# A change to a kernel

A Trainium2 kernel in raw Bass. Each change is traced through the code before it is run; then its result is given, and at the end why.

## The inputs

From the reference program:

~~~python
D_MODEL = 2048
BATCH = 1
SEQ = 512
DEPTH = 1
DEC_BATCH = 8
DEC_SEQ = 8
PAST_LEN = 1024
PAGE_SIZE = 128
HEAD_DIM = 128
POOL_WINDOWS = (2, 4, 8, 16)
POOL_GROUPS = len(POOL_WINDOWS)
POOL_GROUP_WIDTH = D_MODEL // 16
POOL_WIDTH = POOL_GROUPS * POOL_GROUP_WIDTH
POOL_STATE = max(POOL_WINDOWS) - 1
FOX_HEADS = D_MODEL // 256
FOX_WIDTH = FOX_HEADS * HEAD_DIM
MEM_HEADS = 4
MEM_WIDTH = MEM_HEADS * HEAD_DIM
N_MEM = 256
N_BRANCH = 3
IN_COLS = POOL_WIDTH + 3 * FOX_WIDTH + FOX_HEADS + MEM_WIDTH + N_BRANCH * D_MODEL
Q_BLOCK = 128
FORGET_BIAS = 3.0
PEER_HEADS = 8
PEER_N_KEYS = 128
PEER_N_EXPERTS = PEER_N_KEYS * PEER_N_KEYS
PEER_KEY_DIM = 256
PEER_HALF = PEER_KEY_DIM // 2
PEER_TOPK = 16
PEER_BLOCK = 128
RMS_EPS = 1e-6
kernel_name = "pool_fox_mem_peer_hybrid_step"
F32 = jnp.float32
~~~

The reference program's inputs, by name, type and shape:

~~~text
x_prompt: float32 [1, 512, 2048]
x_sample: float32 [8, 8, 2048]
cache_k: float32 [1, 80, 128, 8, 128]
cache_v: float32 [1, 80, 128, 8, 128]
cache_logf: float32 [1, 80, 128, 8]
state_pool: float32 [1, 8, 15, 512]
cache_mem_k: float32 [1, 8, 256, 4, 128]
cache_mem_v: float32 [1, 8, 256, 4, 128]
page_table: int32 [8, 8]
mem_prompt: float32 [1, 256, 2048]
norm_mix_g: float32 [1, 2048]
w_in: float32 [1, 2048, 10248]
b_f: float32 [1, 8]
pool_w: float32 [1, 4, 128, 128]
pool_scale: float32 [1, 512]
mem_norm_g: float32 [1, 2048]
w_mem_k: float32 [1, 2048, 512]
w_mem_v: float32 [1, 2048, 512]
w_up_pool: float32 [1, 512, 2048]
w_up_fox: float32 [1, 1024, 2048]
w_up_mem: float32 [1, 512, 2048]
w_out: float32 [1, 2048, 2048]
norm_ffn_g: float32 [1, 2048]
w_peer_q: float32 [1, 2048, 2048]
peer_subkeys: float32 [1, 8, 2, 128, 128]
peer_u: float32 [1, 16384, 2048]
peer_v: float32 [1, 16384, 2048]
norm_final_g: float32 [2048]
~~~

## The kernel

This version passes the check below. Parts that the changes do not touch are left out, as marked.

~~~python
import numpy as np
from contextlib import ExitStack
import concourse.bass as bass
from concourse import mybir
F32, F32R, I32, U32 = mybir.dt.float32, mybir.dt.float32r, mybir.dt.int32, mybir.dt.uint32
ACT, ALU, AX = mybir.ActivationFunctionType, mybir.AluOpType, mybir.AxisListType
D = 2048
P = 128
KC = D // P
T_P, T_S = 512, 64
T = T_P + T_S
DB, DT = 8, 8
FOX, MEM, HD = 8, 4, 128
N_MEM = 256
PAGES, PAGE = 8, 128
# ... lines 16 to 18 left out
SCALE = float(HD) ** -0.5
EPS = 1e-6
NEG = -1e30
# ... lines 22 to 29 left out
COLS, ROWS = [ND, 0, P, 2 * P], [P, P, P, ND - 2 * P]
# ... lines 31 to 34 left out
RING_K, RING_V = 6, 5
BASE = 16512
O_IDENT, O_SMALL, O_MKT, O_MVTOK, O_GB, O_ATT, O_Z, O_R1 = 0, 512, 1536, 5632, 9728, 17920, 27168, 103200
O_X1 = O_ATT
O_CAUS, O_LF, O_CP, O_CS, O_CNT = O_ATT, O_ATT + 512, O_ATT + 2816, O_ATT + 4864, O_ATT + 8992
O_R2, O_W = O_R1 + KC * T * 4, O_R1 + 2 * KC * T * 4
O_R1T, O_R2T, O_ZT = O_R1 + KC * TB * 4, O_R2 + KC * TB * 4, O_Z + NZ * TB * 4
def build(nc, a):
    ctx = ExitStack()
    def at(name, shape, dtype, offset):
        return nc.alloc_sbuf_tensor_at(name, shape, dtype, offset=BASE + offset)
    live = []
    def sem(name):
        live.append(nc.alloc_semaphore(name=name))
        return live[-1]
# ... lines 50 to 53 left out
    with ctx:
# ... lines 55 to 74 left out
        tps = ctx.enter_context(nc.psum_tensor("tps", [P, 4, 512], F32))
# ... lines 76 to 82 left out
        def hi_half(act, q, j):
            act.wait_ge(q["loaded"][j % 4], 16 * (j // 4 + 1))
            nc.scalar.activation(w_hi[:, j % 4, :], raw[:, j % 4, :], ACT.Copy).then_inc(q["hi"], 1)
        def lo_half(dve, q, j):
            dve.wait_ge(q["hi"], j + 1)
            nc.vector.tensor_tensor(w_lo[:, j % 4, :], raw[:, j % 4, :], w_hi[:, j % 4, :].bitcast(F32), ALU.subtract).then_inc(q["lo"], 1)
        def multiply_half(pe, q, par, h, x_hi, x_lo, cn, out, before=None):
            for c in range(8):
# ... lines 91 to 93 left out
                dst, first, last_c = out(cc)
# ... lines 95 to 100 left out
        def norm_transposed(tag, n_blk, rows, cols, g_in, x_of, load, x_hi, x_lo, stat, xn, beside=None, ahead=None, then_load=None):
# ... lines 102 to 105 left out
            with nc.Block() as block:
# ... lines 107 to 109 left out
                def _(sp):
                    if load:
                        sp.dma_start(x_of(0), load(0)).then_inc(s_x[0], 16)
                    sp.dma_start(g_row[:], g_in.rearrange("(o d) -> o d", o=1).to_broadcast([P, D])).then_inc(s_g, 16)
                    if tag == "mem":
                        for dst, name in ((ident[:], "ident"), (pool_scale, "pool_scale"), (b_f, "b_f")):
                            sp.dma_start(dst, a[name]).then_inc(s_g, 16)
# ... lines 117 to 126 left out
                def _(act):
# ... lines 128 to 137 left out
                    for b in range(n_blk):
                        if b + 1 < n_blk:
                            squares(b + 1)
                        for g in range(4):
                            act.wait_ge(s_tp, 4 * b + g + 1)
                            nc.scalar.activation(x_hi[:, 4 * g:4 * g + 4, cols[b]:cols[b] + rows[b]],
                                                 tps[:, g, 0:4 * rows[b]].rearrange("p (c t) -> p c t", c=4),
                                                 ACT.Copy).then_inc(s_hi, 1)
                @block.vector
                def _(dve):
# ... lines 148 to 159 left out
                    for b in range(n_blk):
                        if b + 1 < n_blk:
                            norm(b + 1)
                        for g in range(4):
                            dve.wait_ge(s_hi, 4 * b + g + 1)
                            nc.vector.tensor_tensor(x_lo[:, 4 * g:4 * g + 4, cols[b]:cols[b] + rows[b]],
                                                    tps[:, g, 0:4 * rows[b]].rearrange("p (c t) -> p c t", c=4),
                                                    x_hi[:, 4 * g:4 * g + 4, cols[b]:cols[b] + rows[b]].bitcast(F32),
                                                    ALU.subtract).then_inc(s_lo, 1)
# ... lines 169 to 206 left out
        def mix_ahead(sp):
            sp.dma_start(xb[:, 0, :], a["x"][0:P, :]).then_inc(s_xl[0], 16)
            sp.dma_start(g_mix[:], a["norm_mix_g"].rearrange("(o d) -> o d", o=1).to_broadcast([P, D])).then_inc(s_gx, 16)
# ... lines 210 to 217 left out
        with nc.Block() as block:
# ... lines 219 to 234 left out
            def _(act):
# ... lines 236 to 245 left out
                def hi_out(b):
                    n, c0 = X_ROWS[b], X_AT[b] - P
                    for g in range(4):
                        act.wait_ge(s_tp, 4 * b + g + 1)
                        dst = x_hi[:, 4 * g:4 * g + 4, c0:c0 + n] if b else x_first[:, 4 * g:4 * g + 4, :]
                        nc.scalar.activation(dst, tps[:, g, 0:4 * n].rearrange("p (c t) -> p c t", c=4), ACT.Copy).then_inc(s_xh, 1)
                def drain_mem(n):
                    act.wait_ge(q["mm"], 2 * n + 2)
                    nc.scalar.activation(mkv_t[:, n, :], acc[:, n % 2, 0, 0:N_MEM], ACT.Copy).then_inc(q["act"], 1)
# ... lines 255 to 272 left out
            def _(dve):
# ... lines 274 to 284 left out
                def lo_out(b):
                    n, c0 = X_ROWS[b], X_AT[b] - P
                    for g in range(4):
                        dve.wait_ge(s_xh, 4 * b + g + 1)
                        nc.vector.tensor_tensor(x_lo[:, 4 * g:4 * g + 4, c0:c0 + n], tps[:, g, 0:4 * n].rearrange("p (c t) -> p c t", c=4),
                                                x_hi[:, 4 * g:4 * g + 4, c0:c0 + n].bitcast(F32), ALU.subtract).then_inc(s_xlo, 1)
# ... lines 291 to 335 left out
        c_p = at("c_p", [FOX, T_P], F32, O_CP)
# ... lines 337 to 384 left out
        s_adr, s_pc, s_ac, s_xf, s_ini, s_park, s_ut = (sem(f"first_{x}") for x in ("drained", "pool_consts", "att_consts", "x_loaded", "ones", "mem_parked", "u_tail"))
# ... lines 386 to 420 left out
        with nc.Block() as block:
# ... lines 422 to 431 left out
            def _(pool):
# ... lines 433 to 435 left out
                pool.dma_start(neg_first[:], a["negsel_p"]).then_inc(s_ac, 16)
# ... lines 437 to 446 left out
                pool.dma_start(g_ffn[:], a["norm_ffn_g"].rearrange("(o d) -> o d", o=1).to_broadcast([P, D])).then_inc(s_late, 16)
# ... lines 448 to 452 left out
            def _(act):
                def drain(i):
                    name, n = A_STRIPES[i]
                    act.wait_ge(s_used, 2 * i + 2)
                    if name == "w_z":
                        dst = k_first[:, n - K0, :] if K0 <= n < V0 else z_first[:, n, :]
                        nc.scalar.activation(dst, ring4(i), ACT.Copy).then_inc(s_adr, 1)
# ... lines 460 to 464 left out
                def power():
                    act.wait_ge(s_fa, 1)
                    nc.scalar.activation(lf2[:], lf2[:], ACT.Exp, scale=-1.0).then_inc(s_fa, 1)
# ... lines 468 to 471 left out
                def copy_v():
                    for g in range(2):
                        act.wait_ge(s_vt, g + 1)
                        nc.scalar.activation(v_first[:, g * 512:(g + 1) * 512], tps[:, 2 + g, :], ACT.Copy).then_inc(s_vc, 1)
                def copy_turned(p):
                    nk = 1 if UNITS0[p][0] == "fox" else 2
# ... lines 478 to 480 left out
                    nc.scalar.activation(pt_f[:, p % 2, 0:nk, :], tps[:, 2, 0:nk * P].rearrange("p (c t) -> p c t", c=nk), ACT.Copy).then_inc(S0["copied"], 1)
                def exps(p):
                    nk = P if UNITS0[p][0] == "fox" else N_MEM
# ... lines 484 to 505 left out
                def drain_out(n):
# ... lines 507 to 509 left out
                    nc.scalar.activation(mo_f[:, n % 2, :], ring4(n, 1), ACT.Copy).then_inc(s_od, 1)
# ... lines 511 to 523 left out
                for g in range(4):
                    act.wait_ge(s_h0t, g + 1)
                    nc.scalar.activation(h_first_t[:, 4 * g:4 * g + 4, :], tps[:, g, :].rearrange("p (c t) -> p c t", c=4), ACT.Copy).then_inc(s_h0c, 1)
                def copy_scores(h):
# ... lines 528 to 530 left out
                    nc.scalar.activation(sc_first[:, h].rearrange("p l k -> p (l k)"), tps[:, h % 2, 0:2 * NKEY], ACT.Copy).then_inc(s_cop, 1)
                for n in range(KC):
                    act.wait_ge(s_used, 2 * (Q_A + n) + 2)
                    nc.scalar.activation(q_first[:, n, :], ring4(n, 1), ACT.Copy).then_inc(s_qd, 1)
# ... lines 535 to 538 left out
            def _(dve):
# ... lines 540 to 547 left out
                def windows(g, w):
                    src, sh, lo = fa, 1, 1
                    while sh < w:
                        dst = fb if src is not fb else fc
# ... lines 552 to 554 left out
                def less_self(g):
# ... lines 556 to 561 left out
                    nc.vector.scalar_tensor_tensor(out=pooled[:, 16:P], in0=src[:, 32:PW0], scalar=1.0 / w, in1=u[:, 16:P],
                                                   op0=ALU.mult, op1=ALU.subtract).then_inc(s_pd, 1)
# ... lines 564 to 578 left out
                nc.vector.tensor_tensor(logf[:, 0:P], lf1[:], lf2[:], ALU.subtract).then_inc(s_fv, 1)
                dve.wait_ge(s_fv, 3)
                dve.wait_ge(s_ini, 1)
                nc.vector.tensor_tensor_scan(c_p[:, 0:P], ones_f[:], logf[:, 0:P], 0.0, ALU.mult, ALU.add).then_inc(s_cp, 1)
                for g in range(4):
                    scaled(g)
                def negmax(p):
                    nk = P if UNITS0[p][0] == "fox" else N_MEM
                    dve.wait_ge(S0["logits"], p + 1)
                    nc.vector.reduce_max(stat_f[:, p % 2:p % 2 + 1], tps[:, p % 2, 0:nk], AX.X).then_inc(S0["max"], 1)
                    dve.wait_ge(S0["max"], p + 1)
                    nc.vector.tensor_scalar(nmax_f[:, p % 2:p % 2 + 1], stat_f[:, p % 2:p % 2 + 1], -SCALE, None, ALU.mult).then_inc(S0["negmax"], 1)
                def normalise(p):
                    nk = P if UNITS0[p][0] == "fox" else N_MEM
# ... lines 593 to 595 left out
                    w = probs_f[:, p % 2, 0:nk]
# ... lines 597 to 620 left out
                for n in range(KC):
                    dve.wait_ge(s_otp, n + 1)
                    dst = x1_first[:, n * P:(n + 1) * P]
                    nc.vector.tensor_tensor(dst, tps[:, 2 + n % 2, 0:P], dst, ALU.add).then_inc(s_oadd, 1)
# ... lines 625 to 643 left out
            def _(pe):
                def one(i, x, out, before=None):
                    for h in range(2):
                        j = 2 * i + h
                        pe.wait_ge(s_al[j % 8], 16 * (j // 8 + 1))
                        for c in range(8):
# ... lines 650 to 652 left out
                            dst, first, last_c = out(cc)
                            last = nc.tensor.matmul(dst, w_a[:, j % 8, c * P:(c + 1) * P], x[:, cc, :], start=(cc == first), stop=(cc == last_c))
# ... lines 655 to 665 left out
                def turn(p):
                    nk = 1 if UNITS0[p][0] == "fox" else 2
# ... lines 668 to 672 left out
                    for k in range(nk):
                        last = nc.tensor.transpose(tps[:, 2, k * P:(k + 1) * P], probs_f[:, p % 2, k * P:(k + 1) * P], ident[:])
                    last.then_inc(S0["turned"], 1)
                def logits(p):
                    kind, h = UNITS0[p]
                    bank = tps[:, p % 2, :]
# ... lines 679 to 683 left out
                    if kind == "fox":
                        nc.tensor.matmul(bank[:, 0:P], z_first[:, Q0 + h, :], k_first[:, h, :], start=True, stop=False)
                        nc.tensor.matmul(bank[:, 0:P], neg_first[:, h, :], c_p[:, 0:P], start=False, stop=False)
                        last = nc.tensor.matmul(bank[:, 0:P], ident[:], causal[:], start=False, stop=True)
                    else:
                        last = nc.tensor.matmul(bank[:, 0:N_MEM], z_first[:, QM0 + h, :], mk_t[:, h, :], start=True, stop=True)
# ... lines 690 to 778 left out
        ones8 = then("ones8", [FOX, T_P], F32)
# ... lines 780 to 782 left out
        c_s = at("c_s", [DB * FOX, PAGES * PAGE + DT], F32, O_CS)
        zero = at("zero", [P, 512], F32, O_W + 33792)
        gate_out = [at("gate_out0", [P, TB], F32, O_Z + F0 * TB * 4), at("gate_out1", [P, TB], F32, O_W + 33792)]
        pages = at("pages", [DB * FOX, PAGES], I32, O_SMALL + 768)
# ... lines 787 to 837 left out
        with nc.Block() as block:
# ... lines 839 to 844 left out
            def _(pool):
# ... lines 846 to 851 left out
                for b in range(DB):
                    pool.dma_start(pages[b * FOX:(b + 1) * FOX, :], by_sample[b:b + 1, :].to_broadcast([FOX, PAGES])).then_inc(s_pgl, 16)
# ... lines 854 to 856 left out
                for k in range(8):
                    pool.dma_start(cells[k], zero[:].unsqueeze(1).to_broadcast([P, N_EXPERTS * ND // (8 * P * 512), 512])).then_inc(s_z1, 16)
# ... lines 859 to 861 left out
                for j in range(PAGES):
                    pool.indirect_dma_start(c_s[:, j * PAGE:(j + 1) * PAGE], None, a["cache_logf"],
# ... lines 864 to 867 left out
                for g in range(4):
                    nc.gpsimd.tensor_copy(st_new[:, g, :, 0:STATE - DT], st_buf[:, g, :, DT:STATE])
                    last = nc.gpsimd.tensor_copy(st_new[:, g, :, STATE - DT:STATE],
# ... lines 871 to 879 left out
                for b in range(DB):
                    pool.dma_start(c_s[b * FOX:(b + 1) * FOX, PAGES * PAGE:],
                                   logf[:, T_P + b * DT:T_P + (b + 1) * DT]).then_inc(s_pln, 16)
# ... lines 883 to 890 left out
                pool.wait_ge(s_lfg, 16 * PAGES)
# ... lines 892 to 894 left out
            def _(act):
                def drain(n):
                    act.wait_ge(q1["mm"], 2 * n + 2)
                    src = acc[:, n % 2, 0, 0:TB]
                    if n < NZ:
                        nc.scalar.activation(z[:, stripe_of(n), :], src, ACT.Copy).then_inc(q1["act"], 1)
# ... lines 901 to 915 left out
                def power():
                    act.wait_ge(s_fa, 1)
                    nc.scalar.activation(lt2[:], lt2[:], ACT.Exp, scale=-1.0).then_inc(s_fa, 1)
# ... lines 919 to 936 left out
            def _(dve):
# ... lines 938 to 950 left out
                def windows(g, w):
                    src, sh, lo = source[g]
                    while sh < w:
                        dst = ub if src is not ub else uc
                        s3 = src[:, PW:].rearrange("p (b c) -> p b c", b=DB)
                        d3 = dst[:, PW:].rearrange("p (b c) -> p b c", b=DB)
                        nc.vector.tensor_tensor(dst[:, lo + sh - 1:PW], src[:, lo + sh - 1:PW], src[:, lo - 1:PW - sh], ALU.add)
                        link(nc.vector.tensor_tensor(d3[:, :, lo + sh:SW], s3[:, :, lo + sh:SW], s3[:, :, lo:SW - sh], ALU.add))
                        src, lo, sh = dst, lo + sh, 2 * sh
                    source[g] = (src, sh, lo)
                def less_self(g):
# ... lines 962 to 965 left out
                    nc.vector.scalar_tensor_tensor(out=pooled[:, 0:TPB], in0=src[:, 16:PW], scalar=1.0 / w, in1=u[:, 0:TPB],
                                                   op0=ALU.mult, op1=ALU.subtract)
                    nc.vector.scalar_tensor_tensor(out=pooled[:, TPB:TB].rearrange("p (b t) -> p b t", b=DB),
                                                   in0=src[:, PW:].rearrange("p (b c) -> p b c", b=DB)[:, :, 16:SW],
                                                   scalar=1.0 / w, in1=u[:, TPB:TB].rearrange("p (b t) -> p b t", b=DB),
                                                   op0=ALU.mult, op1=ALU.subtract).then_inc(s_pd, 1)
# ... lines 972 to 983 left out
                def sigmoid_log():
                    dve.wait_ge(s_fa, 3)
                    dve.wait_ge(s_fv, 2)
                    nc.vector.tensor_tensor(logf[:, P:T], lt1[:], lt2[:], ALU.subtract).then_inc(s_fv, 1)
                def summed():
                    dve.wait_ge(s_fv, 3)
                    dve.wait_ge(s_init, 1)
                    nc.vector.tensor_tensor_scan(c_p[:], ones8[:], logf[:, 0:T_P], 0.0, ALU.mult, ALU.add)
# ... lines 992 to 994 left out
                def candidates():
                    one, two = top_f[:, :, 0, :], top_f[:, :, 1, :]
                    nc.vector.tensor_tensor(cand_f[:, :, 0:16], one[:, :, 0:1].to_broadcast([P, PH, 16]), two, ALU.add)
                    nc.vector.tensor_tensor(cand_f[:, :, 16:72].rearrange("p b (x y) -> p b x y", x=7), one[:, :, 1:8].unsqueeze(3).to_broadcast([P, PH, 7, 8]),
                                            two[:, :, 0:8].unsqueeze(2).to_broadcast([P, PH, 7, 8]), ALU.add)
                    pick(nc.vector.tensor_tensor(cand_f[:, :, 72:80], one[:, :, 8:16], two[:, :, 0:1].to_broadcast([P, PH, 8]), ALU.add))
                def choose(h):
                    pick(sixteen(dve, pick, [(cand_f[:, h, :], rest_cf[:, h % 2, :], best_f[:, h, :], sel_f0[:, h, :])]))
                def shift():
                    nc.vector.tensor_tensor(ebest_f[:], best_f[:], best_f[:, :, 0:1].to_broadcast([P, PH, PTOP]), ALU.subtract).then_inc(s_eb, 1)
                def unpack():
# ... lines 1006 to 1015 left out
                    nc.vector.tensor_tensor(steps_f[:, :, 1:PTOP], tidx_ff[:, :, 0, 1:PTOP], tidx_ff[:, :, 0, 0:PTOP - 1], ALU.subtract)
                    pick(nc.vector.tensor_tensor(sel_bf[:], sel_f0[:], mask_bf[:], ALU.bitwise_and))
                    pick(nc.vector.tensor_copy(sel_ff[:, 1], sel_bf[:]))
                def look_up(side):
                    flat = onehot_f[:].rearrange("p b k x -> p (b k) x")
                    pick(nc.vector.tensor_tensor(flat, sel_ff[:, side].rearrange("p b k -> p (b k)").unsqueeze(2).to_broadcast([P, PH * PTOP, PTOP]),
                                                 (iota_f if side else from_f)[:].unsqueeze(1).to_broadcast([P, PH * PTOP, PTOP]),
                                                 ALU.is_equal if side else ALU.is_ge))
                    pick(nc.vector.tensor_tensor(onehot_f[:], onehot_f[:], (tidx_ff[:, :, 1, :] if side else steps_f[:]).unsqueeze(2).to_broadcast([P, PH, PTOP, PTOP]), ALU.mult))
# ... lines 1025 to 1028 left out
                def weigh():
# ... lines 1030 to 1032 left out
                    pick(nc.vector.tensor_tensor(gate_first[:].rearrange("p (h k) -> p h k", h=PH), ebest_f[:], esum_f[:, 1, :].unsqueeze(2).to_broadcast([P, PH, PTOP]), ALU.mult))
# ... lines 1034 to 1068 left out
            def _(pe):
# ... lines 1070 to 1072 left out
                        if h == 0 and not (isinstance(i, int) and 2 * i + s < 2):
                            pe.wait_ge(q1["act"], 2 * i + s - 1)
                        multiply_half(pe, q1, s % 2, h, x_hi, x_lo, TB, lambda cc: (acc[:, s % 2, 0, 0:TB], 0, KC - 1))
                def mixed(g):
                    pe.wait_ge(s_pd, g + 1)
                    if g == 0:
                        pe.wait_ge(s_pc, 16)
                    nc.tensor.matmul(tps[:, g, 0:TB], pool_w[:, g, :], pooled2[g % 2][:], start=True, stop=True).then_inc(s_ym, 1)
                mix_after = {5: 0, 6: 1, 8: 2, 9: 3}
                for n in range(17):
                    one(n // 2, n % 2)
                    if n in mix_after:
                        mixed(mix_after[n])
                with pe.Fori(8, NS1 // 2) as i:
# ... lines 1087 to 1094 stand in the diff
        O_K = O_R2 + 4 * FOX * HD * 4
        ones = at("ones", [DB * FOX, PAGES * PAGE + DT], F32, O_K + RING_K * 4096)
        k_ring = at("k_ring", [P, RING_K, 1024], F32, O_K)
        s_kl = [sem(f"k_page_loaded{k}") for k in range(RING_K)]
# ... lines 1099 to 1110 stand in the diff
                    page = sp.value_load(pt[0:1, j % 2 * PAGES + j // 2:j % 2 * PAGES + j // 2 + 1], min_val=0, max_val=N_PHYS - 1)
                    sp.dma_start(k_ring[:, j, :], a["cache_k"][bass.ds(page * P, P), :]).then_inc(s_kl[j], 16)
                for k in range(2):
# ... lines 1114 to 1132 stand in the diff
                    r = 64 if n >= 6 else P
                    if n >= 4:
                        pe.wait_ge(s_vtc, n - 3)
                    for k in range(4):
                        c0 = (n // 2) * P
                        last = nc.tensor.transpose(tps[0:r, n % 4, k * P:(k + 1) * P], z[:, V0 + 4 * (n % 2) + k, c0:c0 + r], ident[:])
                    last.then_inc(s_vtp, 1)
        recycle(keep=s_kl)
        v_ring = at("v_ring", [P, RING_V, 1024], F32, O_Z + V0 * TB * 4)
        place = [O_K + RING_K * 4096]
        probs_p = then("probs_prompt", [P, 3, T_P], F32)
        probs_s = then("probs_sample", [P, PAGES * PAGE + T_S], F32)
        pt_p = then("probs_t_prompt", [P, 2, 4, P], F32)
        pt_s = then("probs_t_sample", [P, 9, P + 32], F32)
# ... lines 1147 to 1155 left out
        PAIRS, QUADS = DB // 2, DB // 4
# ... lines 1157 to 1160 left out
        def keys(c, n):
            kind, _, i = units[c][n]
            return {"fox": (i + 1) * P, "mem": N_MEM, "sfox": PAGES * PAGE + T_S, "smem": N_MEM}[kind]
# ... lines 1164 to 1167 left out
        k_items = {u: [(u, b, k) for k in (*range(PAGES), -1) for b in range(2)] if u < PAIRS else [(u, b, 0) for b in range(4)] for u in range(NS)}
# ... lines 1169 to 1204 left out
        def parts_of(c, n):
            nk = keys(c, n)
            return [(bank[:, 0:min(512, nk - 512 * j)], 512 * j) for j, bank in
                    enumerate([p_logits[n % 2]] if c == "p" else s_logits) if nk > 512 * j]
        def probs_of(c, n):
            return probs_p[:, n % 3, :] if c == "p" else probs_s[:]
        def source(item, which, eng):
            u, b, k = item
            if u < PAIRS:
                row = (2 * u + b) * PAGES + k
# ... lines 1215 to 1218 left out
        with nc.Block() as block:
            @block.sync
            def _(sp):
                for item, j in page_no.items():
                    if j < RING_K:
                        continue
                    sp.wait_ge(s_ku, j - RING_K + 1)
                    sp.dma_start(k_ring[:, j % RING_K, :], source(item, "k", sp)).then_inc(s_kl[j % RING_K], 16)
            @block.gpsimd
            def _(pool):
                def place_q(u):
                    nb, nh, q0, dst = (2, FOX, Q0, qz) if u < PAIRS else (4, MEM, QM0, qzm)
                    if u not in (0, PAIRS):
                        pool.wait_ge(S["s"]["logits"], u)
                    for b in range(nb):
                        c0 = TPB + ((u if u < PAIRS else u - PAIRS) * nb + b) * DT
                        last = nc.gpsimd.tensor_copy(dst[:, b, :].rearrange("p (h c) -> p h c", h=nh)[:, :, 0:DT], z[:, q0:q0 + nh, c0:c0 + DT])
# ... lines 1236 to 1252 left out
            def _(dve):
                def negmax(c, n):
# ... lines 1255 to 1269 left out
                    nc.vector.tensor_scalar(nmax[c][:, n % 2:n % 2 + 1], stat[c][:, n % 2, m:m + 1], -SCALE, None, ALU.mult).then_inc(q["negmax"], 1)
# ... lines 1271 to 1308 left out
            def _(act):
                def exps(c, n):
# ... lines 1311 to 1317 left out
                    for j, (src, k0) in enumerate(parts_of(c, n)):
                        ins = nc.scalar.activation(probs_of(c, n)[:, k0:k0 + src.shape[1]], src, ACT.Exp,
                                                   bias=nmax[c][:, n % 2:n % 2 + 1], scale=SCALE,
                                                   accum_out=rsum[c][:, n % 2, j:j + 1])
                    ins.then_inc(q["exps"], 1)
                def copy_turned(c, n, g):
# ... lines 1324 to 1329 left out
                    dst = pt_p[:, n % 2] if c == "p" else pt_s[:]
                    nch = min(4, chunks(c, n) - 4 * g)
                    rows = min(P, keys(c, n) - 4 * g * P)
                    nc.scalar.activation(dst[0:rows, 4 * g:4 * g + nch, 0:P], tbank[0:rows, 0:nch * P].rearrange("p (c t) -> p c t", c=nch),
                                         ACT.Copy).then_inc(s_tc, 1)
                def place_result(u):
# ... lines 1336 to 1338 left out
                    t0 = TPB + g * nb * DT
                    for b in range(nb):
                        if kind == "sfox":
                            src = tbank[:, b * 256:(b + 1) * 256].rearrange("p (h x) -> p h x", h=FOX)[:, :, 0:DT]
                            last = nc.scalar.activation(b_t[:, c:c + nh, t0 + b * DT:t0 + (b + 1) * DT], src, ACT.Copy)
                        else:
                            for h in range(MEM):
                                r0 = h * P + b * 32 + h * DT
                                last = nc.scalar.activation(b_t[:, c + h, t0 + b * DT:t0 + (b + 1) * DT], tbank[:, r0:r0 + DT], ACT.Copy)
# ... lines 1348 to 1355 left out
                    early, late = turns_of(p)
                    copies(early)
                    if p < NP:
                        exps("p", p)
                    copies(late)
                    if p + 1 in soft_at:
                        exps("s", soft_at[p + 1])
            @block.tensor
            def _(pe):
                def make_logits(n):
                    kind, h, i = units["p"][n]
                    bank = p_logits[n % 2]
                    if n >= 2:
                        pe.wait_ge(S["p"]["exps"], n - 1)
# ... lines 1370 to 1376 stand in the diff
                    else:
                        last = nc.tensor.matmul(bank[:, 0:N_MEM], z[:, QM0 + h, (i - 1) * P:i * P], mk_t[:, h, :], start=True, stop=True)
                    last.then_inc(S["p"]["logits"], 1)
                def keys_item(item):
                    u, b, k = item
                    if item == k_items[u][0]:
                        pe.wait_ge(s_qz, u + 1)
                        pe.wait_ge(S["s"]["exps"], u)
                    j = page_no[item]
                    pe.wait_ge(s_kl[j % RING_K], 16 * (j // RING_K + 1))
                    for hh in range(MEM):
                        last = nc.tensor.matmul(s_logits[0][b * 32:(b + 1) * 32, 0:N_MEM], qzm[:, b, hh * 32:(hh + 1) * 32],
                                                k_ring[:, j % RING_K, hh * N_MEM:(hh + 1) * N_MEM],
                                                start=(hh == 0), stop=(hh == MEM - 1), tile_position=(0, b * 32))
# ... lines 1391 to 1394 left out
                QUAD_HEADS = [4 * g + r for r in range(4) for g in range(2)]
                def q_of(b, hh):
                    c0 = 160 * (hh // 4) + 32 * (hh % 4)
                    return qz[:, b, c0:c0 + 32]
                def keys_pair(u, k):
                    if k == 0:
                        pe.wait_ge(s_qz, u + 1)
                        if u:
                            pe.wait_ge(S["s"]["exps"], u)
                    if k < 0:
                        for b in range(2):
                            for g in range(2):
                                r0, half = b * 64 + 32 * g, slice(32 * g, 32 * g + 32)
# ... lines 1408 to 1414 stand in the diff
                                r0 = b * 64 + 32 * (hh // 4)
                                last = nc.tensor.matmul(s_logits[2][r0:r0 + 32, 0:T_S], q_of(b, hh), z[:, K0 + hh, TPB:TB], start=False,
                                                        stop=(hh % 4 == 3), tile_position=(0, r0))
                        last.then_inc(S["s"]["logits"], 1)
                        return
                    if k % 4 == 0:
                        for b in range(2):
# ... lines 1422 to 1428 stand in the diff
                    for hh in QUAD_HEADS:
                        for b, j in enumerate(slots):
                            r0 = b * 64 + 32 * (hh // 4)
                            last = nc.tensor.matmul(s_logits[k // 4][r0:r0 + 32, (k % 4) * P:(k % 4 + 1) * P],
                                                    q_of(b, hh), k_ring[:, j % RING_K, hh * P:(hh + 1) * P],
                                                    start=False, stop=(k % 4 == 3 and hh % 4 == 3), tile_position=(0, r0))
                            if hh == FOX - 1:
                                last.then_inc(s_ku, 1)
                def turn(c, n, g):
                    pe.wait_ge(S[c]["probs"], n + 1)
                    if place_of[(c, n, g)]:
                        pe.wait_ge(s_tc, place_of[(c, n, g)])
                    for k in range(4 * g, min(4 * g + 4, chunks(c, n))):
                        w = min(P, keys(c, n) - k * P)
# ... lines 1443 to 1456 left out
                def values_item(item):
# ... lines 1458 to 1467 left out
                    if u >= PAIRS:
                        for c in range(2):
                            last = nc.tensor.matmul(s_out[b * 32:(b + 1) * 32, :], pt_s[:, c, b * 32:(b + 1) * 32],
                                                    v_ring[:, j % RING_V, c * 512:(c + 1) * 512], start=(c == 0), stop=(c == 1),
                                                    tile_position=(0, b * 32))
# ... lines 1473 to 1477 left out
                    for hh in range(FOX):
                        r0, q0, c0 = b * 64 + hh * DT, 32 * (hh % 4), (2 * b + hh // 4) * HD
                        if k >= 0:
                            l_, r_ = pt_s[:, k, r0:r0 + 32], v_ring[:, j % RING_V, hh * HD:(hh + 1) * HD]
                        else:
                            l_, r_ = pt_s[0:64, PAGES, r0:r0 + 32], v_tok[0:64, 3, hh * HD:(hh + 1) * HD]
                        last = nc.tensor.matmul(s_out[q0:q0 + 32, c0:c0 + HD], l_, r_, start=(b == 0 and k == 0 and hh < 4),
                                                stop=(done and hh == FOX - 1), tile_position=(0, q0), skip_group_check=True)
# ... lines 1486 to 1522 left out
        g_in = at("g_in", [P, 2, 3, TB], F32, O_GB)
        tmp = at("merge_tmp", [P, 2, TB], F32, O_GB + 24 * TB)
# ... lines 1525 to 1547 left out
        with nc.Block() as block:
# ... lines 1549 to 1574 left out
            def _(act):
                def branches(g):
                    nc.scalar.activation(bt_hi[:, 4 * g:4 * g + 4, :], b_t[:, 4 * g:4 * g + 4, :], ACT.Copy).then_inc(s_bh, 1)
                def merge_hi(n):
                    act.wait_ge(s_mrd, n + 1)
                    act.wait_ge(s_bl, 4)
                    nc.scalar.activation(m_hi[:, n, :], merged[:], ACT.Copy).then_inc(s_mh, 1)
# ... lines 1582 to 1593 left out
                for n in range(KC):
# ... lines 1595 to 1597 left out
                    nc.scalar.activation(mo[:, n % 2, :], acc[:, n % 2, 0, 0:TB], ACT.Copy).then_inc(q4["act"], 1)
# ... lines 1599 to 1601 left out
            def _(dve):
                def branches(g):
                    dve.wait_ge(s_bh, g + 1)
                    nc.vector.tensor_tensor(bt_lo[:, 4 * g:4 * g + 4, :], b_t[:, 4 * g:4 * g + 4, :],
                                            bt_hi[:, 4 * g:4 * g + 4, :].bitcast(F32), ALU.subtract).then_inc(s_bl, 1)
# ... lines 1607 to 1619 left out
                def merge_lo(n):
                    dve.wait_ge(s_mh, n + 1)
                    nc.vector.tensor_tensor(m_lo[:, n, :], merged[:], m_hi[:, n, :].bitcast(F32), ALU.subtract).then_inc(s_ml, 1)
                def added(n):
# ... lines 1624 to 1626 left out
                    dst = x1[:, 0:3, n * P:(n + 1) * P]
                    nc.vector.tensor_tensor(dst, tps[:, n % 2, 0:3 * P].rearrange("p (b t) -> p b t", b=3), dst, ALU.add)
                    dst = x1[0:ROWS[3], 3, n * P:(n + 1) * P]
                    nc.vector.tensor_tensor(dst, tps[0:ROWS[3], n % 2, 3 * P:4 * P], dst, ALU.add).then_inc(s_oa, 1)
# ... lines 1631 to 1701 left out
        def split_hi(act, i, s, q):
            for h in range(2):
# ... lines 1704 to 1706 left out
                nc.scalar.activation(slot(j)[0], raw[:, j % 4, :], ACT.Copy).then_inc(q["hi"], 1)
        def split_lo(dve, i, s, q):
            for h in range(2):
# ... lines 1710 to 1712 left out
                nc.vector.tensor_tensor(lo, raw[:, j % 4, :], hi.bitcast(F32), ALU.subtract).then_inc(q["lo"], 1)
# ... lines 1714 to 1720 left out
        def first_halves(sp, name, q, behind=None, halves=0):
# ... lines 1722 to 1778 left out
        rows_at = [O_R1T, O_R2T, O_GB, O_T, O_ZT]
# ... lines 1780 to 1830 left out
        with nc.Block() as block:
# ... lines 1832 to 1888 left out
            def _(act):
                def drain_q(s, n):
# ... lines 1891 to 1894 left out
                    nc.scalar.activation(qp[:, n % 2, :], acc[:, s % 2, 0, 0:TB], ACT.Copy).then_inc(q6["act"], 1)
# ... lines 1896 to 1903 left out
                def copy_scores(h):
# ... lines 1905 to 1908 left out
                    for g in range(2):
                        act.wait_ge(s_sco, 2 * h + g + 1)
                        nc.scalar.activation(sc[:, 2 * g:2 * g + 2].rearrange("p b l k -> p (b l k)"), acc[:, g, 1, :], ACT.Copy).then_inc(s_cop, 1)
# ... lines 1912 to 1932 left out
            def _(dve):
# ... lines 1934 to 1937 left out
                def candidates():
                    one, two = top[:, :, 0, :], top[:, :, 1, :]
                    nc.vector.tensor_tensor(cand[:, :, 0:16], one[:, :, 0:1].to_broadcast([P, NB, 16]), two, ALU.add)
                    nc.vector.tensor_tensor(cand[:, :, 16:72].rearrange("p b (x y) -> p b x y", x=7), one[:, :, 1:8].unsqueeze(3).to_broadcast([P, NB, 7, 8]),
                                            two[:, :, 0:8].unsqueeze(2).to_broadcast([P, NB, 7, 8]), ALU.add)
# ... lines 1943 to 1945 left out
                def shift():
                    nc.vector.tensor_tensor(ebest[:], best[:], best[:, :, 0:1].to_broadcast([P, NB, PTOP]), ALU.subtract).then_inc(s_eb, 1)
# ... lines 1948 to 2113 left out
        with nc.Block() as block:
            @block.sync
            def _(sp):
# ... lines 2117 to 2125 left out
                sp.dma_start(g_row[:], a["norm_final_g"].rearrange("(o d) -> o d", o=1).to_broadcast([P, D])).then_inc(s_g3, 16)
# ... lines 2127 to 2193 left out
            def round_tile(act, tile, par, dst):
                act.wait_ge(s_hm, tile + 1)
                nc.scalar.activation(dst, hf[:, par:par + 1, :], ACT.Copy).then_inc(s_hh, 1)
# ... lines 2197 to 2207 left out
            def _(dve):
                def rest(tile, par, dst, hi):
                    dve.wait_ge(s_hh, tile + 1)
                    nc.vector.tensor_tensor(dst, hf[:, par:par + 1, :], hi.bitcast(F32), ALU.subtract).then_inc(s_hl, 1)
# ... lines 2212 to 2216 left out
                def after(i, s, par, j, build):
# ... lines 2218 to 2225 left out
                    for h in range(2):
                        dve.wait_ge(q7["mm"], 4 * i + 2 * s + h + 5)
                        dst = out_t[:, bass.ds(4 * j + 2 * s + h, 1), :] if not isinstance(j, int) else out_t[:, 4 * j + 2 * s + h:4 * j + 2 * s + h + 1, :]
                        nc.vector.tensor_tensor(dst, acc[:, s, h:h + 1, 0:ND], dst, ALU.add).then_inc(q7["dve"], 1)
# ... lines 2230 to 2261 left out
        with nc.Block() as block:
# ... lines 2263 to 2293 left out
            def _(dve):
                def add(b):
                    r = ROWS[b]
                    dve.wait_ge({1: s_back[0], 2: s_back[1], 3: s_b3}[b], 16)
                    for g in range(4):
                        dst = x1[0:r, b, g * 512:(g + 1) * 512]
                        dve.wait_ge(s_ft, 4 * (b - 1) + g + 1)
                        nc.vector.tensor_tensor(dst, tps[0:r, g, :], dst, ALU.add).then_inc(s_fadd, 1)
# ... lines 2302 to 2332 left out
def _constants():
    ident = np.eye(P, dtype=np.float32)
    negsel_p = np.zeros((FOX, FOX, P), np.float32)
    negsel_s = np.zeros((DB, FOX, DB, FOX, DT), np.float32)
# ... lines 2337 to 2340 left out
    smask = np.full((FOX, DT, DB, DB, DT), NEG, np.float32)
# ... lines 2342 to 2415 left out
~~~

## The check

Each version is built for the chip and then run in the instruction-level simulator with its race detector on. The run must end, and the outputs must be finite and agree with the reference within bounds. A version can fail by a data race, a semaphore race, a deadlock, NaN or inf, wrong values, a read of memory that it has not written, or a refusal by the build. The simulator fills memory that was never written with NaN and refuses most reads of bytes that still belong to an earlier tile.

## Change 1, to the kernel above

~~~diff
--- before.py
+++ after.py
@@ -1087,8 +1087,12 @@
                     one(i, 1)
                     one(i, 2)
         recycle(keep=s_gst)
-        negsel_p = at("negsel_p", [FOX, FOX, P], F32, O_GB)
-        negsel_s = at("negsel_s", [DB * FOX, DB, FOX * DT], F32, O_GB + 4096)
+        n2_p = at("negsel_p", [40, FOX, P], F32, O_GB)
+        negsel_p = at("negsel_p_r", [40, FOX, P], F32R, O_GB)
+        n2_s = at("negsel_s", [2 * DB * FOX, DB, FOX * DT], F32, O_GB + 4096)
+        negsel_s = at("negsel_s_r", [2 * DB * FOX, DB, FOX * DT], F32R, O_GB + 4096)
+        c2_p = at("c_p_parts", [40, T_P], F32R, O_LF)
+        c2_s = at("c_s_parts", [2 * DB * FOX, PAGES * PAGE + DT], F32R, O_CS)
         smask = at("smask", [FOX * DT, DB, T_S], F32, O_GB + 6144)
         b_t = at("b_t", [P, KC, TB], F32, O_R1)
         v_tok = at("v_tok", [P, 4, FOX * HD], F32, O_R2)
@@ -1099,12 +1103,19 @@
         pt = at("pt", [1, DB * PAGES], I32, O_SMALL + 512)
         s_pt, s_ones, s_yc = sem("prep_consts"), sem("prep_ones"), sem("prep_pool_copied")
         s_vtp, s_vtc = sem("v_transposed"), sem("v_copied")
+        s_n0, s_cz, s_cc, s_csh = sem("selector_cleared"), sem("c_p_cleared"), sem("c_parts"), sem("c_s_hi")
+        s_nl = sem("selectors_loaded")
+        c_hi = at("c_s_hi", [DB * FOX, PAGES * PAGE + DT], F32R, O_K + RING_K * 4096)
         with nc.Block() as block:
             @block.sync
             def _(sp):
                 sp.dma_start(pt[:], a["page_table"]).then_inc(s_pt, 16)
-                for dst, name in ((negsel_p[:], "negsel_p"), (negsel_s[:], "negsel_s"), (smask[:], "smask")):
+                for dst, name in ((n2_s[0:64], "negsel_s"), (n2_s[64:128], "negsel_s"), (smask[:], "smask")):
                     sp.dma_start(dst, a[name]).then_inc(s_pt, 16)
+                sp.wait_ge(s_n0, 1)
+                sp.dma_start(n2_p[0:FOX], a["negsel_p"]).then_inc(s_nl, 16)
+                sp.dma_start(n2_p[32:40], a["negsel_p"]).then_inc(s_nl, 16)
+                sp.wait_ge(s_nl, 32)
                 sp.dma_start(mem_both[:], mem_dram).then_inc(s_pt, 16)
                 sp.wait_ge(s_pt, 16 * 5)
                 for j in range(RING_K):
@@ -1114,19 +1125,35 @@
                     sp.wait_ge(s_gst[k], 16 * NGATE // 2)
             @block.gpsimd
             def _(pool):
+                nc.gpsimd.memset(n2_p[:], 0.0).then_inc(s_n0, 1)
                 nc.gpsimd.memset(ones[:], 1.0).then_inc(s_ones, 1)
             @block.scalar
             def _(act):
+                act.wait_ge(s_nl, 32)
+                nc.scalar.activation(negsel_p[:], n2_p[:], ACT.Copy, scale=SCALE)
+                act.wait_ge(s_pt, 16 * 5)
+                nc.scalar.activation(negsel_s[:], n2_s[:], ACT.Copy, scale=SCALE)
                 for n in range(8):
                     r = 64 if n >= 6 else P
                     act.wait_ge(s_vtp, n + 1)
                     nc.scalar.activation(v_tok[0:r, n // 2, (n % 2) * 512:(n % 2 + 1) * 512], tps[0:r, n % 4, :],
                                          ACT.Copy).then_inc(s_vtc, 1)
+                act.wait_ge(s_csh, 1)
+                nc.scalar.activation(c2_s[64:128, :], c_hi[:].bitcast(F32), ACT.Copy)
             @block.vector
             def _(dve):
+                dve.wait_ge(s_ones, 1)
+                nc.vector.tensor_tensor_scan(c_s[:], ones[:], c_s[:], 0.0, ALU.mult, ALU.add).then_inc(s_cc, 1)
+                nc.vector.memset(c2_p[:], 0.0).then_inc(s_cz, 1)
+                dve.wait_ge(s_cc, 1)
+                nc.vector.tensor_scalar(c_hi[:], c_s[:], 1.0 / SCALE, None, ALU.mult).then_inc(s_csh, 1)
+                dve.wait_ge(s_cz, 1)
+                nc.vector.tensor_scalar(c2_p[0:FOX, :], c_p[:], 1.0 / SCALE, None, ALU.mult).then_inc(s_cc, 1)
+                dve.wait_ge(s_csh, 1)
+                nc.vector.scalar_tensor_tensor(out=c2_s[0:64, :], in0=c_s[:], scalar=1.0 / SCALE, in1=c_hi[:].bitcast(F32), op0=ALU.mult, op1=ALU.subtract)
+                dve.wait_ge(s_cc, 2)
+                nc.vector.scalar_tensor_tensor(out=c2_p[32:40, :], in0=c_p[:], scalar=1.0 / SCALE, in1=c2_p[0:FOX, :].bitcast(F32), op0=ALU.mult, op1=ALU.subtract)
                 nc.vector.tensor_copy(b_t[:, 0:4, :], z[:, U0:F0, :]).then_inc(s_yc, 1)
-                dve.wait_ge(s_ones, 1)
-                nc.vector.tensor_tensor_scan(c_s[:], ones[:], c_s[:], 0.0, ALU.mult, ALU.add)
             @block.tensor
             def _(pe):
                 for n in range(8):
@@ -1370,7 +1397,7 @@
                     if kind == "fox":
                         nk = keys("p", n)
                         qh = z[:, Q0 + h, (i - 1) * P:i * P]
-                        nc.tensor.matmul(bank[:, 0:nk], negsel_p[:, h, :], c_p[:, 0:nk], start=True, stop=False)
+                        nc.tensor.matmul(bank[:, 0:nk], negsel_p[:, h, :], c2_p[:, 0:nk], start=True, stop=False)
                         nc.tensor.matmul(bank[:, 0:P], qh, k_first[:, h, :], start=False, stop=False)
                         nc.tensor.matmul(bank[:, P:nk], qh, z[:, K0 + h, 0:nk - P], start=False, stop=False)
                         last = nc.tensor.matmul(bank[:, i * P:nk], ident[:], causal[:], start=False, stop=True)
@@ -1408,7 +1435,7 @@
                                 dst = s_logits[2][r0:r0 + 32, 0:T_S]
                                 nc.tensor.matmul(dst, ident[0:64, half], smask[:, 2 * u + b, :], start=True, stop=False, tile_position=(0, r0))
                                 nc.tensor.matmul(dst, negsel_s[:, 2 * u + b, half],
-                                                 c_s[:, PAGES * PAGE:].rearrange("p (o t) -> p o t", o=1).to_broadcast([64, DB, DT]),
+                                                 c2_s[:, PAGES * PAGE:].rearrange("p (o t) -> p o t", o=1).to_broadcast([128, DB, DT]),
                                                  start=False, stop=False, tile_position=(0, r0))
                         for hh in QUAD_HEADS:
                             for b in range(2):
@@ -1422,7 +1449,7 @@
                             for g in range(2):
                                 r0 = b * 64 + 32 * g
                                 nc.tensor.matmul(s_logits[k // 4][r0:r0 + 32, :], negsel_s[:, 2 * u + b, 32 * g:32 * g + 32],
-                                                 c_s[:, k * PAGE:(k + 4) * PAGE], start=True, stop=False, tile_position=(0, r0))
+                                                 c2_s[:, k * PAGE:(k + 4) * PAGE], start=True, stop=False, tile_position=(0, r0))
                     slots = [page_no[(u, b, k)] for b in range(2)]
                     for j in slots:
                         pe.wait_ge(s_kl[j % RING_K], 16 * (j // RING_K + 1))
~~~

### Trace

1. Hunks in order.
 - Hunk 1: selectors become F32/F32R pairs on the same bytes (n2_p and negsel_p at O_GB, 40 partitions; n2_s and negsel_s at O_GB + 4096, 128 partitions). New: c2_p at O_LF and c2_s at O_CS.
 - Hunk 2: five semaphores, c_hi on the bytes of `ones`, and new DMAs for the selectors.
 - Hunk 3: a Pool memset, two scaling activations, a ScalarE copy into c2_s[64:128], and a rewritten VectorE sequence.
 - Hunk 4: the prompt decay matmul takes negsel_p and c2_p with contraction 40.
 - Hunks 5 and 6: the sample decay matmuls take negsel_s and c2_s with contraction 128, into s_logits at `tile_position=(0, r0)`.

2. Bytes per partition. n2_p is 8*128*4 = 4096 and ends at O_GB + 4096. n2_s is 8*64*4 = 2048 and ends at 6144, where smask begins. smask ends at 8192, and 9728 + 8192 = 17920 = O_ATT, so this region is exactly full. c2_p is 2048 from O_ATT + 512 and ends at 2560, below O_CP at 2816. c2_s is 1032*4 = 4128 from 4864 and ends at 8992 = O_CNT. c_hi is the size of `ones`. No printed neighbour in the partitions is overrun. The other users of partitions 64 to 127 under O_CS are in omitted lines.

3. Does c2_p destroy something live? It covers logf columns 0 to 511. The printed readers of logf are the scan into c_p and the DMA of the tail columns into c_s, both in the preceding block. Whether an output store of logf is still in flight is decided in omitted lines. Nothing printed after this point reads logf.

4. DMA counts. On s_pt: pt, n2_s low, n2_s high, smask and mem_both give 5*16 = 80. SP waits `16 * 5`, and so does ScalarE. The selector pair goes to s_nl: 2*16 = 32, waited as 32 by SP and by ScalarE. Every wait asks for the full total of its DMAs, so partial increments from several engines cannot satisfy one early.

5. Does the zero fill race the loads of n2_p? Pool clears all 40 partitions and increments s_n0. SP has `sp.wait_ge(s_n0, 1)` ahead of both loads. Partitions 8 to 31 keep zero and 0 to 7 and 32 to 39 receive the selectors. ScalarE's in-place scaling waits 32 on s_nl, which can be met only after both loads, hence after the memset. The second scaling waits for 80, so both halves of n2_s have landed. Each in-place activation has equal input and output patterns and no bias.

6. VectorE by hand. s_ones reaches 1, the scan runs over c_s, and s_cc goes to 1. The memset of c2_p takes s_cz to 1. `dve.wait_ge(s_cc, 1)` precedes c_hi, so the scan has finished reading `ones` and writing c_s; s_csh goes to 1. `dve.wait_ge(s_cz, 1)` precedes the write of c2_p[0:8], and s_cc goes to 2. The low part of c2_s waits for s_csh, and the low part of c2_p waits for s_cc at 2. Since s_cc has the two increments in one in-order queue and the second is issued after the wait for the first, value 1 means only the scan. Each same-engine read after write has its semaphore.

7. The low part of c2_s writes over c_s, its own input, element for element. Is another reader of c_s active? ScalarE reads c_hi, not c_s, and writes partitions 64 to 127, which that instruction does not touch. Both only read c_hi. The last decay writes lack increments and are read in the next block. The former scan also ended its block without one, so it depends on the block boundary; whether omitted code adds something is not visible.

8. Start quadrants. For c2_p[32:40] the two inputs, c_p and c2_p[0:8], both start at partition 0; only the output starts at 32. For c2_s[0:64] all start at 0. The two-input quadrant hang that the Trainium skill's VectorE page describes needs inputs in different quadrants, which does not occur.

9. Arithmetic. The exp applies scale SCALE to the logits, so the constant must be about -1/SCALE; its line is left out. Multiplying by SCALE gives about -1. hi = round(c/SCALE) and lo = c/SCALE - hi. In the prompt, partitions h and 32 + h share the selector, so the sum is -(hi + lo). In the sample case lo sits at 0 to 63 and hi at 64 to 127, again with the selector duplicated. The values match the old product closely. Partitions 8 to 31 multiply zero by zero, both written.

10. Waits across engines: SP needs Pool's first memset, ScalarE needs SP and PE, VectorE needs Pool only, and ScalarE's last copy needs VectorE. PE waits for s_vtc, which ScalarE supplies after selector work. No cycle. The five extra semaphores are recycled with the rest; their total cannot be formed.

11. Matmul operands. The prompt product is F32R on both sides, 40 rows, 128 output columns, output at partition 0; nk is a multiple of 128. It joins an accumulation with fp32 matmuls, all adding fp32 in PSUM. Every F32R operand was written as F32R by an engine, the padding by `memset(c2_p[:])`.

12. Is the sample product legal? `negsel_s[:, 2 * u + b, 32 * g:32 * g + 32]` is a stationary operand of 32 columns, and the output is s_logits rows r0 to r0 + 31 with r0 = 0, 32, 64, 96 and `tile_position=(0, r0)`. This is column tiling: column group r0/32 alone must be selected. Formerly both operands were plain F32. Now both are F32R, and the Trainium skill's PSUM page states that float32r matmuls force col_grp to 0xf, all four groups. A matmul that forces all groups cannot name a single column tile at 32, 64 or 96.

13. Does a printed passing line show F32R with a nonzero column position? The tiled matmuls have ident, smask, k_ring and v_ring, all F32. The F32R matmuls of multiply_half write at full width. So no printed case supports the combination. The first trip of keys_pair with k = 0, b = 0, g = 1 already has r0 = 32. The Trainium skill does not say outright that the build rejects it, but the forced group contradicts the requested position. The tail product with k < 0 meets the same question.

14. Weighing. The synchronisation and aliasing close on printed lines: s_n0 and s_nl for the selectors, s_cc and s_csh for the decay parts. The remaining serious matter is step 12, a float32r matmul placed in a 32-column tile off partition 0. It would be met at the build, before any simulated result. The forecast is a refusal by the build; should the tile be accepted, the likely outcome is a pass, with hidden users of partitions 64 to 127 at O_CS as the lesser risk.

Verdict before the run: the build refuses it (chance of passing: 38 in 100).

### Result

The version was refused by the build.

~~~text
AssertionError: memset: ap has dtype dt.float32r, which MEMSET cannot write (the compiler back end fails NEFF generation with NCC_IXCG864, an ISA check); memset a float32 bitcast of the access pattern instead, ap.bitcast(dt.float32), which fills it with the constant's float32 bits (a float32r matmul truncates the low 12 mantissa bits of whatever the tile holds)
  line 2427, in kernel: build(nc, a)
  line 1143, in build: @block.vector
  line 1147, in _: nc.vector.memset(c2_p[:], 0.0).then_inc(s_cz, 1)
~~~

## Trying a fix

The message names MEMSET and dtype float32r. Its line 1147, reached through the vector block at 1143 and `build` at 2427, is `nc.vector.memset(c2_p[:], 0.0)`. The first hunk declares `c2_p` as `[40, T_P]` in F32R, so the fill is issued with an output dtype that MEMSET cannot write. The build stops there, before any simulation. Step 11 relied on this memset as an F32R write, which is the slip.

A repair must still write finite values to partitions 8 to 31 as long as these rows enter the contraction, because nothing else writes them, and, as long as `dve.wait_ge(s_cz, 1)` stands, must keep the increment of `s_cz`. Viewing the output as F32 does both. Declaring `c2_p` itself as F32 would also take the F32R writes and product away. The other added memset fills `n2_p`, which is already F32.

~~~diff
--- before.py
+++ after.py
@@ -1145,5 +1145,5 @@
                 dve.wait_ge(s_ones, 1)
                 nc.vector.tensor_tensor_scan(c_s[:], ones[:], c_s[:], 0.0, ALU.mult, ALU.add).then_inc(s_cc, 1)
-                nc.vector.memset(c2_p[:], 0.0).then_inc(s_cz, 1)
+                nc.vector.memset(c2_p[:].bitcast(F32), 0.0).then_inc(s_cz, 1)
                 dve.wait_ge(s_cc, 1)
                 nc.vector.tensor_scalar(c_hi[:], c_s[:], 1.0 / SCALE, None, ALU.mult).then_inc(s_csh, 1)
~~~

The fill becomes an ordinary F32 memset over the same bytes, and zero loses nothing when its low mantissa bits are cut. Order, counts and space stay as they were. The patch itself brings little risk. What may now show is the float32r product of `negsel_s` and `c2_s` at column positions 32, 64 and 96, which the build never reached. That open question outweighs the rest, so the chance is near even. Chance of passing: 50 in 100.

The patched version was refused by the build.

~~~text
DOES NOT COMPILE: (Matmult: I-11991)Source Kernel "kernel:"File "kernel.py",line 1451 [INTERNAL_ERROR] [NCC_IXCG864] ISA check failed
 6# 0x000055CFF979959B in bin/walrus_driver
[cut]
~~~

### A second try, on top of the first

The first fault is gone: the memset builds, and one it hid now shows. The message, cut in its stack, names Matmult I-11991 at line 1451, the selector product in `keys_pair` under `if k % 4 == 0`. Change 1 made both operands float32r but left them in 32-column tiles with `tile_position=(0, r0)`. Step 12 raised this form. The Trainium skill's PSUM page says float32r matmuls force all four column groups, so that conflict is the likely ISA failure; the message names no field.

A repair needs a full-width product. For one `u`, `negsel_s[:, 2 * u:2 * u + 2, :]` flattens to 128 columns, and column `b * 64 + 32 * g + c` belongs to row `r0 + c`. One matmul therefore replaces four and stays float32r. The tail product has the same slip.

~~~diff
--- before.py
+++ after.py
@@ -1435,7 +1435,7 @@
                                 dst = s_logits[2][r0:r0 + 32, 0:T_S]
                                 nc.tensor.matmul(dst, ident[0:64, half], smask[:, 2 * u + b, :], start=True, stop=False, tile_position=(0, r0))
-                                nc.tensor.matmul(dst, negsel_s[:, 2 * u + b, half],
-                                                 c2_s[:, PAGES * PAGE:].rearrange("p (o t) -> p o t", o=1).to_broadcast([128, DB, DT]),
-                                                 start=False, stop=False, tile_position=(0, r0))
+                        nc.tensor.matmul(s_logits[2][:, 0:T_S], negsel_s[:, 2 * u:2 * u + 2, :].rearrange("p b c -> p (b c)"),
+                                         c2_s[:, PAGES * PAGE:].rearrange("p (o t) -> p o t", o=1).to_broadcast([128, DB, DT]),
+                                         start=False, stop=False)
                         for hh in QUAD_HEADS:
                             for b in range(2):
@@ -1446,9 +1446,6 @@
                         return
                     if k % 4 == 0:
-                        for b in range(2):
-                            for g in range(2):
-                                r0 = b * 64 + 32 * g
-                                nc.tensor.matmul(s_logits[k // 4][r0:r0 + 32, :], negsel_s[:, 2 * u + b, 32 * g:32 * g + 32],
-                                                 c2_s[:, k * PAGE:(k + 4) * PAGE], start=True, stop=False, tile_position=(0, r0))
+                        nc.tensor.matmul(s_logits[k // 4][:, :], negsel_s[:, 2 * u:2 * u + 2, :].rearrange("p b c -> p (b c)"),
+                                         c2_s[:, k * PAGE:(k + 4) * PAGE], start=True, stop=False)
                     slots = [page_no[(u, b, k)] for b in range(2)]
                     for j in slots:
~~~

Both products now have 128 rows and 128 columns from partition 0, so no column tile is asked of a float32r matmul. The full-width start clears all four quadrants of the bank, and each quadrant keeps its own stop in the loop over `QUAD_HEADS`. No semaphore moves. Risks are the simulator's accounting of a wide start with narrow continuations, the 40-row prompt product, and hidden users of partitions 64 to 127 at `O_CS`. Chance of passing: 62 in 100.

The patched version passed the check.

The run confirms that the patched version builds and passes; it was not run on a chip. The two patches together cure both faults for the check and give up neither the split nor float32r. The tail product was changed in the same patch, and no run tested it alone. "A repair needs a full-width product" is too strong: plain F32 views would leave the form of the `k_ring` products, which builds in column tiles. The message does not show which field the check refused.

## Why change 1 failed

Two rules of the build decide the case. By the first message, MEMSET cannot write float32r. By the second run, this float32r product in 32-column tiles fails an ISA check; the forced column groups on the Trainium skill's PSUM page are the likely reason. Before the change, the decay products read plain F32 selectors, `c_p` and `c_s`; the sample ones built in column tiles, and no `c2_p` needed clearing.

On a chip. The build refuses this version, so no program exists and nothing reaches a chip.

The trace in hindsight. The refusal was forecast, but the fault met first was another: step 11 held it and passed it, "Every F32R operand was written as F32R by an engine, the padding by `memset(c2_p[:])`". Step 14 called step 12 "The remaining serious matter", which left the memset out, as did its likely pass "should the tile be accepted".

Once the memset was mended, the build refused a float32r sample product, as steps 12 and 13 expected. The patched version's pass at full width fits that reading, though the runs do not show whether the tile at `r0` = 0 or only the later ones were refused.

Step 3 lists one scan of `logf`; an earlier block prints a second, over `logf[:, 0:P]`. Its possible output store stays unseen.

To carry over. When a change allocates a tile as float32r and clears it, check that the clearing instruction may write that dtype: memset may not, but a memset of its F32 bitcast may. When it turns a column-tiled matmul into float32r, check the tile as well: here the build refused the product in 32-column tiles and took it at full width.
